# Two-layer hybrid mixer trunk with routed experts and gated projections

A Trainium2 kernel in Tile, and a series of changes to it. Each change is traced through the code, then its result is given.

The kernel keeps the residual `h` in SBUF and runs two layers, each a mixer (`even_mixer` or `odd_mixer`), then `moe`, then `ple`. Weights arrive in chunks of two units through rings of `raw` tiles. `split` turns each unit into a high and a low F32R part, and `mm3` accumulates three products of the parts in PSUM on TensorE. `moe` runs 16 experts in a static loop, one 128-row block each, and handles overflow blocks in a dynamic loop `tc.For_i(0, nx, 1)`. The framework orders all engines and DMAs by tracking tile accesses in code order, and a slot passes to a new tile only after the old tile's accessors are done.

## The inputs

The reference program's inputs, by name, type and shape:

~~~text
x: float32 [1, 512, 1024]
p: float32 [2, 1, 512, 256]
norm_mix: float32 [2, 1024]
norm_ffn: float32 [2, 1024]
norm_final: float32 [1024]
ab_w_in: float32 [1, 1024, 3592]
ab_w_out: float32 [1, 1024, 1024]
a_lam_q1: float32 [1, 64]
a_lam_k1: float32 [1, 64]
a_lam_q2: float32 [1, 64]
a_lam_k2: float32 [1, 64]
a_subln: float32 [1, 128]
b_conv: float32 [1, 4, 1024]
b_igate_bias: float32 [1, 4]
b_fgate_bias: float32 [1, 4]
b_norm: float32 [1, 128]
cd_w_in: float32 [1, 1024, 3596]
cd_w_out: float32 [1, 1024, 1024]
c_conv: float32 [1, 4, 1536]
c_a_log: float32 [1, 4]
c_dt_bias: float32 [1, 4]
c_norm: float32 [1, 128]
d_fgate_bias: float32 [1, 4]
moe_w_group: float32 [2, 1024, 4]
moe_b_group: float32 [2, 4]
moe_w_router: float32 [2, 1024, 16]
moe_b_router: float32 [2, 16]
moe_w_gate: float32 [2, 16, 1024, 512]
moe_w_up: float32 [2, 16, 1024, 512]
moe_w_down: float32 [2, 16, 512, 1024]
ple_w_gate: float32 [2, 1024, 1024]
ple_w_proj: float32 [2, 256, 1024]
~~~

## The kernel

This version passes the check below. Parts that the changes do not touch are left out, as marked.

~~~python
import math
from contextlib import ExitStack
import concourse.bass as bass
import concourse.tile as tile
from concourse import mybir
from concourse._compat import with_exitstack
F32 = mybir.dt.float32
F32R = mybir.dt.float32r
BF = mybir.dt.bfloat16
I32 = mybir.dt.int32
AF = mybir.ActivationFunctionType
OP = mybir.AluOpType
AX = mybir.AxisListType
S = 512
DM = 1024
T = 4
KD = 8
NH = 4
HD = 128
NE = 16
FF = 512
EPS = 1e-6
NEG = -1e30
NX = 7
C_ID, C_IOTA, C_I16, C_E128, C_ONE, C_PIDX, C_GLOB = 0, 128, 256, 272, 288, 289, 296
C_MT, C_CH, C_LT, C_SEL, C_LOAD = 296, 424, 552, 680, 896
C_MN, C_COS, C_SIN, C_EVEN = 1192, 1704, 2216, 1536
C_BAND, C_MP, C_MS, C_ODD, C_END = 2728, 3624, 3752, 1152, 3880
P_SUB, P_BN, P_CN, P_CB, P_CC, P_GE, P_GO, P_RB, P_END = 0, 1, 2, 3, 35, 83, 86, 89, 91
RAW, SPLIT, MORE = 3, 4, 3
AHEAD = (2, 2)
RB = {"v": 4, "w": 8, "c0": 10, "c1": 10}
PB = {"m": 4, "w": 4}
ODD_ORDER = ["C0", "C1", "V", "D0", "C2", "C3", ("C0", "C1"), "D1", ("D0", "C2"), "D2", "D3", ("C3", "D1", "D2", "D3")]
EVEN_OUT = [(0, 1, 2, 3), (4, 5, 6, 7)]
def _head(name):
    return int(name[1]) + (NH if name[0] == "D" else 0)
def _outs(heads):
    return [("out", nh, heads[i], heads[i + 1]) for nh in range(2) for i in range(0, len(heads), 2)]
def _layer_units(layer):
    if layer == 0:
        u = [("T", 2, k) for k in range(4)] + [("gates", 0)]
        for n in range(NH):
            u += [("F", 0, n), ("F", 1, n)]
        u += [("T", 5, k) for k in range(4)] + [("T", 6, k) for k in range(4)]
        for n in range(NH):
            u += [("F", 3, n), ("F", 4, n)]
        for heads in EVEN_OUT:
            u += _outs(heads)
    else:
        u = [("gates", 1)]
        for o in ODD_ORDER:
            if o == "V":
                u += [("T", 8, k) for k in range(4)]
            elif isinstance(o, tuple):
                u += _outs([_head(n) for n in o])
            else:
                u += [("F", i, int(o[1])) for i in ((0, 1, 2, 3) if o[0] == "C" else (6, 7))]
    if len(u) % 2:
        u += [("pad",)]
    u += [("router", layer), ("p", layer), ("pp", 0), ("pp", 1)]
    for e in range(NE + 1):
        u += [(m, e, k) if e < NE else ("pad",) for m in ("gate", "up") for k in range(4)]
        u += [("down", e - 1, k) if e else ("pad",) for k in range(4)]
    for nh in range(2):
        u += [("pg", nh, k) for k in range(4)]
    return u
UNITS = _layer_units(0) + _layer_units(1)
FIRST = [UNITS.index(("router", l)) // 2 + 2 for l in range(2)]
@with_exitstack
def tile_hybrid_trunk(ctx, tc, x, wst, gains, small, lam, cst, out, stop=None):
    nc = tc.nc
    def pool_(name, bufs, **k):
        return tc.tile_pool(name=name, bufs=bufs, reuse_waits="tile", **k)
    const = ctx.enter_context(pool_("const", 1))
    st = ctx.enter_context(pool_("st", 2))
    dram = ctx.enter_context(tc.tile_pool(name="dram", bufs=1, space=bass.MemoryType.DRAM))
    mm = nc.tensor.matmul
# ... lines 79 to 81 left out
    tt = nc.vector.tensor_tensor
    nc.scalar.preload_act_table_set("natural_log_exp_and_others")
    h = const.tile([128, T, DM], F32, name="h")
    for t in range(T):
        nc.sync.dma_start(out=h[:, t, :], in_=x[t * 128:(t + 1) * 128, :])
    sm = const.tile([128, P_END], F32, name="sm")
    nc.gpsimd.dma_start(out=sm, in_=small)
    cs = const.tile([128, C_GLOB], F32, name="cs")
    nc.gpsimd.dma_start(out=cs, in_=cst[:, :C_GLOB])
    ident = cs[:, C_ID:C_ID + 128]
    iota = cs[:, C_IOTA:C_IOTA + 128]
    epsc = const.tile([128, 1], F32, name="epsc")
    nc.vector.memset(epsc, EPS)
    onesm = const.tile([128, 128], F32, name="onesm")
    nc.vector.memset(onesm, 1.0)
    onesb = const.tile([128, 128], BF, name="onesb")
    nc.vector.memset(onesb, 1.0)
    identb = const.tile([128, 128], BF, name="identb")
    nc.vector.tensor_copy(identb, ident)
    maskc = const.tile([128, 128], BF, name="maskc")
    maskq = const.tile([128, 128], BF, name="maskq")
    ltri = const.tile([128, 128], BF, name="ltri")
    sel = const.tile([36, NH, 128], F32R, name="sel")
    with pool_("cload", 1) as cl:
        c2 = cl.tile([128, C_LOAD], F32, name="c2")
        nc.gpsimd.dma_start(out=c2, in_=cst[:, C_MT:C_MT + C_LOAD])
        nc.vector.tensor_copy(maskq, c2[:, 0:128])
        nc.vector.tensor_copy(maskc, c2[:, 128:256])
        nc.vector.tensor_copy(ltri, c2[:, 256:384])
        nc.vector.tensor_copy(sel, c2[:36, 384:896].rearrange("p (h c) -> p h c", h=NH))
    class W:
        psum = None
        banks = {}
        ring = ""
        pos = 0
        next = 0
        loaded = {}
        more = None
    rawp = ctx.enter_context(pool_("rawp", RAW))
    wp = ctx.enter_context(pool_("wp", SPLIT))
    gp = ctx.enter_context(pool_("gp", 1))
    xt = (const.tile([128, KD, S], F32R, name="xth"), const.tile([128, KD, S], F32R, name="xtl"))
    def banks(cx, **n):
        W.psum = cx.enter_context(pool_("psum", 1, space=bass.MemoryType.PSUM))
        W.banks = n
        W.ring = "w"
    def pm(shape):
        return W.psum.tile(shape, F32, name="m", bufs=W.banks["m"])
    def pw(shape):
        n = W.ring if W.ring in W.banks else "w"
        return W.psum.tile(shape, F32, name=n, bufs=W.banks[n])
    def load(c, src, eng=None, pool=None):
        r = (pool or (W.more if W.more and c % 2 else rawp)).tile([128, 2, 1024], F32, name="raw")
        (eng or nc.sync).dma_start(out=r, in_=src)
        return r
    def split(src, a=None):
        hi = wp.tile([128, 1024], F32R, name="whi")
        nc.scalar.copy(hi, src)
        lo = wp.tile([128, 1024], F32R, name="wlo")
        nc.vector.tensor_sub(lo, src, hi.bitcast(F32))
        if a:
            return (hi.rearrange("p (a b) -> p a b", a=a), lo.rearrange("p (a b) -> p a b", a=a))
        return hi, lo
    def ahead(eng=None, pool=None):
        c = W.next
        W.loaded[c] = load(c, wst[c], eng, pool)
        W.next += 1
    def unit(kind, a=None):
        while UNITS[W.pos][0] == "pad":
            W.pos += 1
        assert UNITS[W.pos][0] == kind, (UNITS[W.pos], kind)
        c, half = divmod(W.pos, 2)
        if c not in W.loaded:
            W.next = c
            ahead()
        W.pos += 1
        return split(W.loaded[c][:, half, :], a)
    def mm3(ps, l, r, start, stop):
        mm(ps, l[0], r[0], start=start, stop=False)
        mm(ps, l[0], r[1], start=False, stop=False)
        mm(ps, l[1], r[0], start=False, stop=stop)
    def norm_tile(pool, t, gbc):
        ss = st.tile([128, 2], F32, name="nss", bufs=4)
        xn = pool.tile([128, DM], F32, name="xn")
        act(xn, h[:, t, :], AF.Square, accum_out=ss[:, 0:1])
        act(ss[:, 1:2], ss[:, 0:1], AF.Ln, bias=epsc, scale=1.0 / DM)
        act(ss[:, 0:1], ss[:, 1:2], AF.Exp, scale=-0.5)
        stt(xn, h[:, t, :], ss[:, 0:1], gbc, op0=OP.mult, op1=OP.mult)
        return xn
    def to_T(src, t):
        for half in range(2):
            ps = pw([128, 4, 128])
            for d in range(4):
                k = 4 * half + d
                nc.tensor.transpose(ps[:, d, :], src[:, k * 128:(k + 1) * 128], ident)
            o = (slice(None), slice(4 * half, 4 * half + 4), slice(t * 128, (t + 1) * 128))
            nc.scalar.copy(xt[0][o], ps)
            nc.vector.tensor_sub(xt[1][o], ps, xt[0][o].bitcast(F32))
    def gain_bc(i):
        g = gp.tile([128, DM], F32, name="gbc")
        nc.scalar.dma_start(out=g, in_=gains[i:i + 1, :].to_broadcast([128, DM]))
        return g
    def proj_f(w):
        ps = pm([128, S])
        for k in range(KD):
            mm3(ps, (w[0][:, k, :], w[1][:, k, :]), (xt[0][:, k, :], xt[1][:, k, :]), k == 0, k == KD - 1)
        return ps
    def proj_t(emit):
        ps = [pm([128, 512]) for _ in range(T)]
        for i in range(4):
            w = unit("T", 2)
            for t in range(T):
                c = slice(t * 128, (t + 1) * 128)
                for j in range(2):
                    k = 2 * i + j
                    mm3(ps[t], (xt[0][:, k, c], xt[1][:, k, c]), (w[0][:, j, :], w[1][:, j, :]), k == 0, k == 7)
        for t in range(T):
            emit(t, ps[t])
    def values(v):
        def emit(t, ps):
            for n in range(NH):
                nc.scalar.copy(v[n][:, t, :HD], ps[:, n * 128:(n + 1) * 128])
        proj_t(emit)
    def conv_silu(tmp, ps, wcol, o, scale=1.0):
        acc = tmp()
        act(acc, ps, AF.Copy, scale=sm[:, wcol + 3:wcol + 4])
        for j in range(1, 4):
            stt(acc[:, j:], ps[:, :S - j], sm[:, wcol + 3 - j:wcol + 4 - j], acc[:, j:], op0=OP.mult, op1=OP.add)
        e = tmp()
        nc.gpsimd.tensor_scalar(e, acc, -80.0, None, op0=OP.max)
        act(e, e, AF.Exp, scale=-1.0)
        act(e, e, AF.Ln, bias=1.0)
        act(e, e, AF.Exp, scale=-1.0)
        stt(o, acc, scale, e, op0=OP.mult, op1=OP.mult)
    def rows_split(r, rows):
        nc.vector.memset(r.bitcast(F32), 0.0)
        nc.scalar.copy(r[0:4, :], rows)
        nc.vector.tensor_sub(r[32:36, :], rows, r[0:4, :].bitcast(F32))
    def bcast(rows, n, which=None):
        ps = pw([128, S])
        mm(ps, (sel if which is None else which)[:, n, :], rows, start=True, stop=True)
        return ps
    def log_sigmoid_rows(r4, ps, r0, bias):
        f, a = r4(), r4()
        ts(f, ps[r0:r0 + 4, :], bias, None, op0=OP.add)
        ts(a, f, -1.0, None, op0=OP.mult)
        tt(a, a, f, op=OP.max)
        act(a, a, AF.Exp, scale=-1.0)
        act(a, a, AF.Ln, bias=1.0)
        stt(f, f, 0.0, a, op0=OP.min, op1=OP.subtract)
        return f, a
    def cols_of(c, rows):
        ps = pw([128, T, NH])
        for t in range(T):
            nc.tensor.transpose(ps[:, t, :], rows[:, t * 128:(t + 1) * 128], ident[:4, :4])
        nc.vector.tensor_copy(c, ps)
    def mean_ln(tmp, src, scale):
        sq = tmp()
        act(sq, src, AF.Square)
        ps = pw([128, S])
        mm(ps, onesm, sq, start=True, stop=True)
        l = tmp()
        act(l, ps, AF.Ln, bias=epsc, scale=scale)
        return l
    def out_proj(mix):
        m = len(mix)
        for nh in range(2):
            w = [unit("out", 2) for _ in range(m // 2)]
            for t in range(T):
                c = slice(t * 128, (t + 1) * 128)
                ps = pm([128, 512])
                for j in range(m):
                    x_, w_ = mix[j], w[j // 2]
                    mm3(ps, (x_[0][:, c], x_[1][:, c]), (w_[0][:, j % 2, :], w_[1][:, j % 2, :]), j == 0, j == m - 1)
                r = slice(nh * 512, (nh + 1) * 512)
                tt(h[:, t, r], h[:, t, r], ps, op=OP.add)
    def softmax_block(p, ps, n):
        nm = st.tile([128, 4], F32, name="nm", bufs=6)
        nc.vector.reduce_max(nm[:, 0:1], ps[:, :n], axis=AX.X)
        ts(nm[:, 1:2], nm[:, 0:1], -1.0, None, op0=OP.mult)
        act(p[:, :n], ps[:, :n], AF.Exp, bias=nm[:, 1:2], accum_out=nm[:, 2:3])
        nc.vector.reciprocal(nm[:, 3:4], nm[:, 2:3])
        return p, nm[:, 3:4]
    def put_T(wt, p, i):
        ps = pw([128, 4, 128])
        for j in range(i + 1):
            nc.tensor.transpose(ps[:, j, :], p[:, j * 128:(j + 1) * 128], ident)
        nc.scalar.copy(wt[:, :i + 1, i * 128:(i + 1) * 128], ps[:, :i + 1, :])
    def put_Tj(wt, p, i):
        ps = pw([128, 4, 128])
        for j in range(i + 1):
            nc.tensor.transpose(ps[:, j, :], p[:, j * 128:(j + 1) * 128], ident)
        for j in range(i + 1):
            nc.scalar.copy(wt[j][:, i * 128:(i + 1) * 128], ps[:, j, :])
    def pv(v, wt):
        o = pw([128, S])
        for j in range(T):
            w = wt[j] if isinstance(wt, list) else wt[:, j]
            mm(o[:, j * 128:], v[:, j, :HD], w[:, j * 128:], start=(j == 0), stop=(j == T - 1))
        return o
    yrow = dram.tile([NE * 128 + 1, DM], F32, name="yrow")
    xrow = dram.tile([S, DM], F32, name="xrow")
    def norm_T(gi):
        with pool_("np", 4) as np_:
            g = gain_bc(gi)
            for t in range(T):
                to_T(norm_tile(np_, t, g), t)
    def finish(pool, src, bufs=7):
        hi = pool.tile([128, S], F32R, name="mixh", bufs=bufs)
        lo = pool.tile([128, S], F32R, name="mixl", bufs=bufs)
        nc.scalar.copy(hi, src)
        nc.vector.tensor_sub(lo, src, hi.bitcast(F32))
        return hi, lo
    def even_mixer():
        with ExitStack() as cx:
            banks(cx, m=5, w=3)
            norm_T(0)
            mp = cx.enter_context(pool_("mp", 2))
            xp = cx.enter_context(pool_("xp", 2))
            tmp = lambda: mp.tile([128, S], F32, name="tmp", bufs=8)
            ce = mp.tile([128, C_EVEN], F32, name="ce", bufs=1)
            nc.gpsimd.dma_start(out=ce, in_=cst[:, C_MN:C_MN + C_EVEN])
            mn, cosb, sinb = ce[:, 0:S], ce[:, S:2 * S], ce[:, 2 * S:3 * S]
            cosb = cosb[:, None, :].to_broadcast([128, 2, S])
            sinb = sinb[:, None, :].to_broadcast([128, 2, S])
            acol = mp.tile([128, T, NH], F32, name="acol", bufs=1)
            ecol = mp.tile([128, T, NH], F32, name="ecol", bufs=1)
            mrs = mp.tile([36, S], F32R, name="mrs", bufs=1)
            lmb = st.tile([128, 4], F32, name="lmb", bufs=1)
            sgain = st.tile([128, 1], F32, name="sgain", bufs=1)
            nlam = lmb[:, 2:3]
            lm = mp.tile([128, 4, 64], F32, name="lm", bufs=1)
            nc.gpsimd.dma_start(out=lm, in_=lam[None].to_broadcast([128, 4, 64]))
            lmt = mp.tile([128, 2, 64], F32, name="lmt", bufs=1)
            tt(lmt, lm[:, 0:4:2, :], lm[:, 1:4:2, :], op=OP.mult)
# ... lines 317 to 320 left out
            ts(lmb[:, 2:3], lmb[:, 2:3], -lam_init, None, op0=OP.add)
            ts(sgain, sm[:, P_SUB:P_SUB + 1], 1.0 - lam_init, None, op0=OP.mult)
            va = [mp.tile([128, T, HD + 1], F32, name="v", bufs=6) for _ in range(NH)]
            values(va)
            gps = proj_f(unit("gates", 8))
            r4 = lambda: tmp()[0:4, :]
            lf, ar = log_sigmoid_rows(r4, gps, 32, sm[32:36, P_GE:P_GE + 1])
# ... lines 328 to 341 left out
            for n in range(NH):
                qk = mp.tile([128, 2, S], F32, name="qk")
# ... lines 344 to 346 left out
                sw = mp.tile([128, 2, S], F32, name="sw", bufs=1)
# ... lines 348 to 352 left out
                wt = mp.tile([128, 4, S], F32, name="wt", bufs=1)
                for i in range(T):
# ... lines 355 to 362 left out
                    c1 = st.tile([128, 1], F32, name="c1", bufs=4)
# ... lines 364 to 372 left out
            vb = [mp.tile([128, T, HD + 1], F32, name="v", bufs=6) for _ in range(NH)]
# ... lines 374 to 376 left out
            og = mp.tile([128, T, 512], F32, name="og", bufs=1)
# ... lines 378 to 382 left out
            for n in range(NH):
                qk = mp.tile([128, 2, S], F32, name="qk")
# ... lines 385 to 390 left out
                at = mp.tile([128, 4, S], F32, name="wt", bufs=1)
# ... lines 392 to 403 left out
                dn = st.tile([128, 2, T], F32, name="dn")
# ... lines 405 to 411 left out
                for t in range(T):
                    c = slice(t * 128, (t + 1) * 128)
                    ts(o[:, c], nd[t // 2][:, t % 2, :HD], dn[:, 0, t:t + 1], None, op0=OP.mult)
                    act(sq[:, c], o[:, c], AF.Square, accum_out=dn[:, 1, t:t + 1])
# ... lines 416 to 421 left out
                for t in range(T):
                    nc.tensor.transpose(ps[:, t, :], o3[:, t, :], ident)
                ps = ps.rearrange("p t d -> p (t d)")
                hi = xp.tile([128, S], F32R, name="mixh", bufs=7)
                lo = xp.tile([128, S], F32R, name="mixl", bufs=7)
                bn = sm[:, P_BN:P_BN + 1]
                act(hi, ps, AF.Copy, scale=bn)
                stt(lo, ps, bn, hi.bitcast(F32), op0=OP.mult, op1=OP.subtract)
                mixb.append((hi, lo))
            out_proj(mixb)
    def odd_mixer():
        with ExitStack() as cx:
            banks(cx, **PB)
            norm_T(2)
            mp = cx.enter_context(pool_("mp", 2))
            xp = cx.enter_context(pool_("xp", 2))
            tmp = lambda: mp.tile([128, S], F32, name=W.ring, bufs=RB[W.ring])
            co = mp.tile([128, C_ODD], F32, name="co", bufs=1)
            nc.gpsimd.dma_start(out=co, in_=cst[:, C_BAND:C_BAND + C_ODD])
            band = lambda i: co[:, 128 * i:128 * i + 128][:, None, :].to_broadcast([128, T, 128])
            mpos = co[:, C_MP - C_BAND:C_MP - C_BAND + 128]
            mstr = co[:, C_MS - C_BAND:C_MS - C_BAND + 128]
            idb = ident[:, None, :].to_broadcast([128, T, 128])
            q3 = lambda a: a.rearrange("p (c i) -> p c i", c=T)
            blk = lambda a, c: a[:, c * 128:(c + 1) * 128]
            bcol = mp.tile([128, T, NH], F32, name="bcol", bufs=1)
            betc = mp.tile([128, T, NH], F32, name="betc", bufs=1)
            ktc = mp.tile([128, T, NH], F32, name="ktc", bufs=1)
            brs = mp.tile([36, S], F32R, name="brs", bufs=1)
            crs = mp.tile([36, S], F32R, name="crs", bufs=1)
            gps = proj_f(unit("gates", 8))
            r4 = lambda: tmp()[0:4, :]
            one4 = cs[0:4, C_ONE:C_ONE + 1].to_broadcast([4, S])
            ea = st.tile([4, 1], F32, name="ea", bufs=1)
            act(ea, sm[0:4, P_GO + 1:P_GO + 2], AF.Exp)
            sp, sa = r4(), r4()
            ts(sp, gps[0:4, :], sm[0:4, P_GO:P_GO + 1], None, op0=OP.add)
            ts(sa, sp, -1.0, None, op0=OP.mult)
            tt(sa, sa, sp, op=OP.max)
# ... lines 461 to 468 left out
            be = r4()
            ts(be, gps[32:36, :], -80.0, None, op0=OP.max)
            act(be, be, AF.Exp, scale=-1.0)
            act(be, be, AF.Ln, bias=1.0)
# ... lines 473 to 475 left out
            tt(ktc, ktc, betc, op=OP.mult)
            lf, fc = log_sigmoid_rows(r4, gps, 64, sm[64:68, P_GO:P_GO + 1])
            nc.vector.tensor_tensor_scan(fc, one4, lf, 0.0, op0=OP.mult, op1=OP.subtract)
            rows_split(crs, fc)
            mix = {}
            def mixer_c(o_, n):
                q, k, v = tmp(), tmp(), tmp()
                conv_silu(tmp, proj_f(unit("F", 8)), P_CC + 4 * n, q)
                conv_silu(tmp, proj_f(unit("F", 8)), P_CC + 4 * (NH + n), k)
                conv_silu(tmp, proj_f(unit("F", 8)), P_CC + 4 * (2 * NH + n), v)
                gc = tmp()
                nc.scalar.copy(gc, proj_f(unit("F", 8)))
                for src, sc in ((q, HD ** -0.5), (k, 1.0)):
                    l = mean_ln(tmp, src, 1.0)
                    act(l, l, AF.Exp, scale=-0.5)
                    stt(src, src, sc, l, op0=OP.mult, op1=OP.mult)
                bb = bcast(brs, n)
                dc = st.tile([128, 2, T], F32, name="dc")
# ... lines 494 to 503 left out
                tt(qd, qd, q, op=OP.mult)
                col = lambda a: a[:, :, None].to_broadcast([128, T, 128])
                ps = pw([128, T, 128])
                for c in range(T):
                    nc.tensor.transpose(ps[:, c, :], blk(k, c), ident)
                kt = tmp()
                nc.scalar.copy(q3(kt), ps)
# ... lines 511 to 564 left out
                for c in range(T):
# ... lines 566 to 571 left out
                    if c < T - 1:
                        ps = pw([128, 128])
                        mm(ps, blk(kd, c), blk(u, c), start=True, stop=True)
                        s2 = mp.tile([128, 128], F32, name="state")
# ... lines 576 to 619 left out
    zero = const.tile([128, DM // 128], F32, name="zero")
    nc.vector.memset(zero, 0.0)
    nc.gpsimd.dma_start(out=yrow[NE * 128:, :].rearrange("o (p d) -> (o p) d", p=128), in_=zero)
    def moe(cx, layer):
        W.more = cx.enter_context(pool_("more", MORE))
        kp_ = cx.enter_context(pool_("kp", 1, side="right"))
        cw = kp_.tile([128, 2, T], F32, name="cw")
        rowi = kp_.tile([128, 2, T], I32, name="rowi")
        exi = kp_.tile([1, 8], I32, name="exi")
        exf = kp_.tile([1, 8], F32, name="exf")
        toki = kp_.tile([128, NE], I32, name="toki")
        tokx = kp_.tile([128, NX], F32, name="tokx")
        tokn = kp_.tile([128, 1], I32, name="tokn")
        cnt = kp_.tile([128, 1], F32, name="cnt")
        xloc = kp_.tile([128, 2, T], F32, name="xloc")
        pj = kp_.tile([128, T, DM], F32, name="pj")
        banks(cx, m=4, w=4)
        def gather(idx):
            xg = kp_.tile([128, DM], F32, name="xg", bufs=3)
            nc.gpsimd.indirect_dma_start(out=xg, out_offset=None, in_=xrow,
                                         in_offset=bass.IndirectOffsetOnAxis(ap=idx, axis=0))
            return xg
        with pool_("ro", 1) as rp:
# ... lines 643 to 654 left out
            rl = rp.tile([20, S], F32, name="rl")
# ... lines 656 to 659 left out
            lg = rp.tile([128, T, 20], F32, name="lg")
# ... lines 661 to 663 left out
            def first_max(v, w, ii, name, one=None):
                m = rp.tile([128, T], F32, name=name + "m")
                nc.vector.reduce_max(m, v, axis=AX.X)
                b = lambda a: a[:, :, None].to_broadcast([128, T, w])
                o = rp.tile([128, T, w], F32, name=name + "o")
                tt(o, v, b(m), op=OP.is_equal)
                tt(o, o, ii, op=OP.mult)
                f = rp.tile([128, T], F32, name=name + "f")
# ... lines 672 to 678 left out
            pen = rp.tile([128, T, 4], F32, name="pen")
            ts(pen, go, -NEG, NEG, op0=OP.mult, op1=OP.add)
            ev = rp.tile([128, T, NE], F32, name="ev")
            tt(ev.rearrange("p t (g e) -> p t g e", g=4), lg[:, :, 4:20].rearrange("p t (g e) -> p t g e", g=4),
               pen[:, :, :, None].to_broadcast([128, T, 4, 4]), op=OP.add)
            o12 = rp.tile([128, 2, T, NE], F32, name="o12")
            m1, o1 = first_max(ev, NE, i16, "a", o12[:, 0])
            ev2 = rp.tile([128, T, NE], F32, name="ev2")
            stt(ev2, o1, 3 * NEG, ev, op0=OP.mult, op1=OP.add)
            m2, o2 = first_max(ev2, NE, i16, "b", o12[:, 1])
            ob = rp.tile([128, T, NE], BF, name="ob")
# ... lines 690 to 697 left out
            wb = rp.tile([128, 2, 2, T, NE], BF, name="wb")
            wx = rp.tile([128, 2, 2, T, NX], BF, name="wx")
# ... lines 700 to 704 left out
            om = rp.tile([128, 2, T, NE], F32, name="om", bufs=3)
            pos = rp.tile([128, 2, T], F32, name="pos")
            tt(om, o12, bj(pp[:, :T, :]), op=OP.mult)
            nc.vector.reduce_sum(pos, om, axis=AX.X)
            def tokens(at, w, n):
                wh = rp.tile([128, 2, T, 128], BF, name="wh")
                tp = pw([128, n])
                for t in range(T):
                    for j in range(2):
                        ts(wh[:, j, t, :], iota, at[:, j, t:t + 1], None, op0=OP.is_equal)
                        for m in range(2):
                            mm(tp, wh[:, j, t, :], w[:, j, m, t, :], start=(t + j + m == 0), stop=(t == T - 1 and j + m == 2))
                return tp
            nc.vector.tensor_copy(toki, tokens(pos, wb, NE))
            xg = [gather(toki[:, e:e + 1]) for e in range(2)]
            tot = rp.tile([128, NE], F32, name="tot")
            nc.vector.tensor_copy(tot, pp[:, T, :])
            ext = rp.tile([128, 2, NE], F32, name="ext")
# ... lines 723 to 727 left out
            xe = rp.tile([1, 8, NE], F32, name="xe")
# ... lines 729 to 734 left out
            rb = rp.tile([128, NE], F32, name="rb")
            tt(rb, ext[:, 1, :], ext[:, 0, :], op=OP.subtract)
            ts(rb, rb, 128.0, -128.0, op0=OP.mult, op1=OP.add)
            sums = rp.tile([128, 2, 2, T], F32, name="sums")
            for i, a in enumerate((e128, rb)):
                om = rp.tile([128, 2, T, NE], F32, name="om", bufs=3)
                tt(om, o12, a[:, None, None, :].to_broadcast([128, 2, T, NE]), op=OP.mult)
                nc.vector.reduce_sum(sums[:, i], om, axis=AX.X)
            over = rp.tile([128, 2, T], F32, name="over")
            rowf = rp.tile([128, 2, T], F32, name="rowf")
# ... lines 745 to 752 left out
            eqx = rp.tile([128, 2, T, NX], F32, name="eqx")
# ... lines 754 to 756 left out
            ge = rp.tile([128, 2, T, NX], F32, name="ge")
# ... lines 758 to 760 left out
            slot = rp.tile([128, 2, T], F32, name="slot")
# ... lines 762 to 770 left out
            pt = rp.tile([128, T, 4], F32, name="pt")
            tt(pt, lg[:, :, 0:4], b4(gm), op=OP.subtract)
            act(pt, pt, AF.Exp)
            ptop = rp.tile([128, T], F32, name="ptop")
            nc.vector.reduce_sum(ptop, pt, axis=AX.X)
            nc.vector.reciprocal(ptop, ptop)
            ee = rp.tile([128, T], F32, name="ee")
            tt(ee, m2, m1, op=OP.subtract)
            act(ee, ee, AF.Exp)
            er = rp.tile([128, T], F32, name="er")
# ... lines 781 to 793 left out
        with pool_("wk", 2) as wk:
            def turned(xg, emit):
                for half in range(2):
                    ps = pw([128, 4, 128])
                    for d in range(4):
                        k = 4 * half + d
                        nc.tensor.transpose(ps[:, d, :], xg[:, k * 128:(k + 1) * 128], ident)
                    emit(slice(4 * half, 4 * half + 4), ps)
            def split_x(e, xg):
                c = slice((e % T) * 128, (e % T + 1) * 128)
                eh, el = xt[0][:, :, c], xt[1][:, :, c]
                def emit(k, ps):
                    nc.scalar.copy(eh[:, k, :], ps)
                    nc.vector.tensor_sub(el[:, k, :], ps, eh[:, k, :].bitcast(F32))
                turned(xg, emit)
                return eh, el
            def swiglu(g, u):
                s = wk.tile([128, FF], F32, name="sg")
                ts(s, g, -80.0, None, op0=OP.max)
                act(s, s, AF.Exp, scale=-1.0)
                act(s, s, AF.Ln, bias=1.0)
                act(s, s, AF.Exp, scale=-1.0)
                tt(s, s, g, op=OP.mult)
                tt(s, s, u, op=OP.mult)
                ps = pw([128, 4, 128])
                for f in range(4):
                    nc.tensor.transpose(ps[:, f, :], s[:, f * 128:(f + 1) * 128], ident)
                return ps
            def split_h(ps):
                hh = wk.tile([128, 4, 128], F32R, name="hh")
                hl = wk.tile([128, 4, 128], F32R, name="hl")
                nc.scalar.copy(hh, ps)
                nc.vector.tensor_sub(hl, ps, hh.bitcast(F32))
                return hh, hl
            xs = [split_x(0, xg[0])]
            hs = None
            for e in range(NE + 1):
                if e < NE:
# ... lines 832 to 834 left out
                    for m in ("gate", "up"):
                        ps = pm([128, FF])
                        for kp in range(4):
                            w = unit(m, 2)
                            for j in range(2):
                                k = 2 * kp + j
                                mm3(ps, (xs[e][0][:, k, :], xs[e][1][:, k, :]), (w[0][:, j, :], w[1][:, j, :]), k == 0, k == 7)
                        gu.append(ps)
                        if m == "gate" and e + 1 < NE:
                            xs.append(split_x(e + 1, xg[e + 1]))
                    hh, hl = split_h(swiglu(*gu))
                last, hs = hs, (hh, hl)
                if e:
                    yp = [pm([128, 512]) for _ in range(2)]
                    for f in range(4):
                        w = unit("down")
                        for nh in range(2):
                            r = slice(nh * 512, (nh + 1) * 512)
                            mm3(yp[nh], (last[0][:, f, :], last[1][:, f, :]), (w[0][:, r], w[1][:, r]), f == 0, f == 3)
                    y = wk.tile([128, DM], F32, name="y")
                    for nh in range(2):
                        nc.scalar.copy(y[:, nh * 512:(nh + 1) * 512], yp[nh])
                    put = nc.scalar.dma_start(out=yrow[(e - 1) * 128:e * 128, :], in_=y)
            for _ in range(2):
                ahead(pool=W.more)
            with tc.issue_after(put.ins):
                nx = nc.values_load(exi[0:1, NX:NX + 1], min_val=0, max_val=NX,
                                    skip_runtime_bounds_check_because="1024 places fill at most 7 further blocks")
            with tc.For_i(0, nx, 1) as xi:
                ex = nc.sync.value_load(exi[0:1, bass.ds(xi, 1)], min_val=0, max_val=NE - 1)
                xgx = gather(tokn)
                eq = wk.tile([128, NX], F32, name="eq", bufs=1)
                ef = wk.tile([128, 1], F32, name="ef", bufs=1)
                stt(eq, cs[:, C_IOTA:C_IOTA + NX], cnt, tokx, op0=OP.is_equal, op1=OP.mult)
                nc.vector.reduce_sum(ef, eq, axis=AX.X)
                nc.vector.tensor_copy(tokn, ef)
                ts(cnt, cnt, 1.0, None, op0=OP.add)
                src = lambda c: wst[bass.ds(ex * 6 + (FIRST[layer] + c), 1)].rearrange("o p a b -> (o p) a b")
                raw = {}
                def part(c, i, a=None):
                    if c not in raw:
                        raw[c] = load(c, src(c), pool=rawp)
                    return split(raw[c][:, i, :], a)
                xx = split_x(0, xgx)
                gu = []
                for m in range(2):
                    ps = pm([128, FF])
                    for kp in range(4):
                        w = part(2 * m + kp // 2, kp % 2, 2)
                        for j in range(2):
                            k = 2 * kp + j
                            mm3(ps, (xx[0][:, k, :], xx[1][:, k, :]), (w[0][:, j, :], w[1][:, j, :]), k == 0, k == 7)
                    gu.append(ps)
                hh, hl = split_h(swiglu(*gu))
                yp = [pm([128, 512]) for _ in range(2)]
                for f in range(4):
                    w = part(10 + f // 2, f % 2)
                    for nh in range(2):
                        r = slice(nh * 512, (nh + 1) * 512)
                        mm3(yp[nh], (hh[:, f, :], hl[:, f, :]), (w[0][:, r], w[1][:, r]), f == 0, f == 3)
                y = wk.tile([128, DM], F32, name="y")
                for nh in range(2):
                    nc.scalar.copy(y[:, nh * 512:(nh + 1) * 512], yp[nh])
                sc = wk.tile([128, 2, 2, 128], F32, name="sc", bufs=1)
                scT = wk.tile([128, T, 128], F32, name="scT", bufs=1)
                ps = pw([128, T, 128])
                for t in range(T):
                    for j in range(2):
                        ts(sc[:, t % 2, j, :], iota, xloc[:, j, t:t + 1], cw[:, j, t:t + 1], op0=OP.is_equal, op1=OP.mult)
                    tt(sc[:, t % 2, 0, :], sc[:, t % 2, 0, :], sc[:, t % 2, 1, :], op=OP.add)
                    nc.tensor.transpose(ps[:, t, :], sc[:, t % 2, 0, :], ident)
                nc.vector.tensor_copy(scT, ps)
                ts(xloc, xloc, -128.0, None, op0=OP.add)
                for t in range(T):
                    for nh in range(2):
                        r = slice(nh * 512, (nh + 1) * 512)
                        ps = pm([128, 512])
                        mm(ps, scT[:, t, :], y[:, r], start=True, stop=True)
                        tt(h[:, t, r], h[:, t, r], ps, op=OP.add)
        W.more = None
        return cw, rowi, pj
    def ple(cx, layer, cw, rowi, pj):
        mp = cx.enter_context(pool_("pl", 1))
        for t in range(T):
            for j in range(2):
                yg = mp.tile([128, DM], F32, name="yg", bufs=8)
                last = nc.gpsimd.indirect_dma_start(
                    out=yg, out_offset=None, in_=yrow,
                    in_offset=bass.IndirectOffsetOnAxis(ap=rowi[:, j, t:t + 1], axis=0))
                stt(h[:, t, :], yg, cw[:, j, t:t + 1], h[:, t, :], op0=OP.mult, op1=OP.add)
            to_T(h[:, t, :], t)
        with tc.issue_after(last.ins):
            for _ in range(AHEAD[layer]):
                ahead(nc.gpsimd)
        for nh in range(2):
            w = [unit("pg", 2) for _ in range(4)]
            for t in range(T):
                ps = pm([128, 512])
                c = slice(t * 128, (t + 1) * 128)
                for k in range(KD):
                    wk = w[k // 2]
                    mm3(ps, (xt[0][:, k, c], xt[1][:, k, c]), (wk[0][:, k % 2, :], wk[1][:, k % 2, :]), k == 0, k == 7)
                s = mp.tile([128, 512], F32, name="sg", bufs=3)
                r = slice(nh * 512, (nh + 1) * 512)
                ts(s, ps, -80.0, None, op0=OP.max)
                act(s, s, AF.Exp, scale=-1.0)
                act(s, s, AF.Ln, bias=1.0)
                act(s, s, AF.Exp, scale=-1.0)
                tt(s, s, pj[:, t, r], op=OP.mult)
                tt(h[:, t, r], h[:, t, r], s, op=OP.add)
    def finish_h():
        for t in range(T):
            nc.sync.dma_start(out=out[t * 128:(t + 1) * 128, :], in_=h[:, t, :])
    for layer in range(2):
        (odd_mixer if layer else even_mixer)()
        if stop == f"mix{layer}":
            return finish_h()
        with ExitStack() as cx:
            r = moe(cx, layer)
            ple(cx, layer, *r)
        if stop == f"ple{layer}":
            return finish_h()
    with pool_("np", 2) as np_:
        g = gain_bc(4)
        for t in range(T):
            nc.sync.dma_start(out=out[t * 128:(t + 1) * 128, :], in_=norm_tile(np_, t, g))
def _constants():
    import numpy as np
    c = np.zeros((128, C_END), np.float32)
    p = np.arange(128)[:, None]
# ... lines 965 to 970 left out
    c[:, C_PIDX:C_PIDX + 1] = p
    c[:, C_MT:C_MT + 128] = np.where(f > p, -1e30, 0)
    c[:, C_CH:C_CH + 128] = np.where((p < 64) & (f >= 64), -1e30, 0)
    c[:, C_LT:C_LT + 128] = p < f
    for n in range(NH):
        for r in (n, 32 + n):
            c[r, C_SEL + 128 * n:C_SEL + 128 * (n + 1)] = 1
# ... lines 978 to 1055 left out
_NAMES = ["x", "wst", "gains", "small", "lam", "cst"]
def kernel(**inputs):
# ... lines 1058 to 1065 left out
    for name in _NAMES:
        a = _np.ascontiguousarray(packed[name])
        arrays[f"in_{name}_dram"] = a
        args.append(nc.dram_tensor(f"in_{name}_dram", a.shape, _mybir.dt.from_np(a.dtype), kind="ExternalInput").ap())
    args.append(nc.dram_tensor("out_0_dram", (S, DM), F32, kind="ExternalOutput").ap())
# ... lines 1071 to 1075 left out
~~~

## The check

Each version is built for the chip and then run in the instruction-level simulator with its race detector on. The run must end, and the outputs must be finite and agree with the reference within bounds. A version can fail by a data race (a PSUM bank conflict among them), a semaphore race, a deadlock, NaN or inf, wrong values, a read of memory that it has not written, or a refusal by the build. The simulator fills memory that was never written with NaN and refuses most reads of bytes that still belong to an earlier tile. Tile gives a tile its slot at its first write; tiles of one tag take their slots in the order in which the code first writes them, while other ready work may be reordered; a deadlock over slots is found when the kernel is built.

## Change 1, to the kernel above

~~~diff
--- before.py
+++ after.py
@@ -82,12 +82,8 @@
     tt = nc.vector.tensor_tensor
     nc.scalar.preload_act_table_set("natural_log_exp_and_others")
     h = const.tile([128, T, DM], F32, name="h")
-    for t in range(T):
-        nc.sync.dma_start(out=h[:, t, :], in_=x[t * 128:(t + 1) * 128, :])
     sm = const.tile([128, P_END], F32, name="sm")
-    nc.gpsimd.dma_start(out=sm, in_=small)
     cs = const.tile([128, C_GLOB], F32, name="cs")
-    nc.gpsimd.dma_start(out=cs, in_=cst[:, :C_GLOB])
     ident = cs[:, C_ID:C_ID + 128]
     iota = cs[:, C_IOTA:C_IOTA + 128]
     epsc = const.tile([128, 1], F32, name="epsc")
@@ -102,13 +98,6 @@
     maskq = const.tile([128, 128], BF, name="maskq")
     ltri = const.tile([128, 128], BF, name="ltri")
     sel = const.tile([36, NH, 128], F32R, name="sel")
-    with pool_("cload", 1) as cl:
-        c2 = cl.tile([128, C_LOAD], F32, name="c2")
-        nc.gpsimd.dma_start(out=c2, in_=cst[:, C_MT:C_MT + C_LOAD])
-        nc.vector.tensor_copy(maskq, c2[:, 0:128])
-        nc.vector.tensor_copy(maskc, c2[:, 128:256])
-        nc.vector.tensor_copy(ltri, c2[:, 256:384])
-        nc.vector.tensor_copy(sel, c2[:36, 384:896].rearrange("p (h c) -> p h c", h=NH))
     class W:
         psum = None
         banks = {}
@@ -130,6 +119,10 @@
     def pw(shape):
         n = W.ring if W.ring in W.banks else "w"
         return W.psum.tile(shape, F32, name=n, bufs=W.banks[n])
+    def gain_bc(i):
+        g = gp.tile([128, DM], F32, name="gbc")
+        nc.sync.dma_start(out=g, in_=gains[i:i + 1, :].to_broadcast([128, DM]))
+        return g
     def load(c, src, eng=None, pool=None):
         r = (pool or (W.more if W.more and c % 2 else rawp)).tile([128, 2, 1024], F32, name="raw")
         (eng or nc.sync).dma_start(out=r, in_=src)
@@ -146,6 +139,16 @@
         c = W.next
         W.loaded[c] = load(c, wst[c], eng, pool)
         W.next += 1
+    def load_x(t):
+        nc.sync.dma_start(out=h[:, t, :], in_=x[t * 128:(t + 1) * 128, :])
+    load_x(0)
+    nc.sync.dma_start(out=cs, in_=cst[:, :C_GLOB])
+    gain = gain_bc(0)
+    ahead()
+    for t in range(1, T):
+        load_x(t)
+    nc.sync.dma_start(out=sm, in_=small)
+    nc.vector.tensor_copy(identb, ident)
     def unit(kind, a=None):
         while UNITS[W.pos][0] == "pad":
             W.pos += 1
@@ -177,14 +180,12 @@
             o = (slice(None), slice(4 * half, 4 * half + 4), slice(t * 128, (t + 1) * 128))
             nc.scalar.copy(xt[0][o], ps)
             nc.vector.tensor_sub(xt[1][o], ps, xt[0][o].bitcast(F32))
-    def gain_bc(i):
-        g = gp.tile([128, DM], F32, name="gbc")
-        nc.scalar.dma_start(out=g, in_=gains[i:i + 1, :].to_broadcast([128, DM]))
-        return g
-    def proj_f(w):
+    def proj_f(w, parts=1):
         ps = pm([128, S])
-        for k in range(KD):
-            mm3(ps, (w[0][:, k, :], w[1][:, k, :]), (xt[0][:, k, :], xt[1][:, k, :]), k == 0, k == KD - 1)
+        for i in range(parts):
+            c = slice(i * S // parts, (i + 1) * S // parts)
+            for k in range(KD):
+                mm3(ps[:, c], (w[0][:, k, :], w[1][:, k, :]), (xt[0][:, k, c], xt[1][:, k, c]), k == 0, k == KD - 1)
         return ps
     def proj_t(emit):
         ps = [pm([128, 512]) for _ in range(T)]
@@ -281,11 +282,19 @@
         return o
     yrow = dram.tile([NE * 128 + 1, DM], F32, name="yrow")
     xrow = dram.tile([S, DM], F32, name="xrow")
-    def norm_T(gi):
+    def norm_T(g, more=None):
         with pool_("np", 4) as np_:
-            g = gain_bc(gi)
             for t in range(T):
                 to_T(norm_tile(np_, t, g), t)
+            if more:
+                more(np_)
+    def masks(pool):
+        c2 = pool.tile([128, C_LOAD], F32, name="c2", bufs=1)
+        nc.gpsimd.dma_start(out=c2, in_=cst[:, C_MT:C_MT + C_LOAD])
+        nc.vector.tensor_copy(maskq, c2[:, 0:128])
+        nc.vector.tensor_copy(maskc, c2[:, 128:256])
+        nc.vector.tensor_copy(ltri, c2[:, 256:384])
+        nc.vector.tensor_copy(sel, c2[:36, 384:896].rearrange("p (h c) -> p h c", h=NH))
     def finish(pool, src, bufs=7):
         hi = pool.tile([128, S], F32R, name="mixh", bufs=bufs)
         lo = pool.tile([128, S], F32R, name="mixl", bufs=bufs)
@@ -295,7 +304,7 @@
     def even_mixer():
         with ExitStack() as cx:
             banks(cx, m=5, w=3)
-            norm_T(0)
+            norm_T(gain, masks)
             mp = cx.enter_context(pool_("mp", 2))
             xp = cx.enter_context(pool_("xp", 2))
             tmp = lambda: mp.tile([128, S], F32, name="tmp", bufs=8)
@@ -432,7 +441,7 @@
     def odd_mixer():
         with ExitStack() as cx:
             banks(cx, **PB)
-            norm_T(2)
+            norm_T(gain_bc(2))
             mp = cx.enter_context(pool_("mp", 2))
             xp = cx.enter_context(pool_("xp", 2))
             tmp = lambda: mp.tile([128, S], F32, name=W.ring, bufs=RB[W.ring])
@@ -449,7 +458,7 @@
             ktc = mp.tile([128, T, NH], F32, name="ktc", bufs=1)
             brs = mp.tile([36, S], F32R, name="brs", bufs=1)
             crs = mp.tile([36, S], F32R, name="crs", bufs=1)
-            gps = proj_f(unit("gates", 8))
+            gps = proj_f(unit("gates", 8), 2)
             r4 = lambda: tmp()[0:4, :]
             one4 = cs[0:4, C_ONE:C_ONE + 1].to_broadcast([4, S])
             ea = st.tile([4, 1], F32, name="ea", bufs=1)
@@ -480,9 +489,10 @@
             mix = {}
             def mixer_c(o_, n):
                 q, k, v = tmp(), tmp(), tmp()
-                conv_silu(tmp, proj_f(unit("F", 8)), P_CC + 4 * n, q)
-                conv_silu(tmp, proj_f(unit("F", 8)), P_CC + 4 * (NH + n), k)
-                conv_silu(tmp, proj_f(unit("F", 8)), P_CC + 4 * (2 * NH + n), v)
+                pt = 1 if n else 2
+                conv_silu(tmp, proj_f(unit("F", 8), pt), P_CC + 4 * n, q)
+                conv_silu(tmp, proj_f(unit("F", 8), pt), P_CC + 4 * (NH + n), k)
+                conv_silu(tmp, proj_f(unit("F", 8), pt), P_CC + 4 * (2 * NH + n), v)
                 gc = tmp()
                 nc.scalar.copy(gc, proj_f(unit("F", 8)))
                 for src, sc in ((q, HD ** -0.5), (k, 1.0)):
~~~

The change reorders the opening loads onto `nc.sync`, fetches the first gain row and weight chunk early, builds the masks inside `norm_T`, and lets `proj_f` run its columns in two parts. Two things are to be checked: whether the first half of `ps` in `proj_f` keeps its sums when the second half starts, and whether every read of `cs` through `ident` follows the DMA that fills it.

In `proj_f` the tile `ps` is 512 fp32 columns, one 2 KiB bank. With `parts=2` the first part issues 24 matmuls on columns 0 to 255, and the second issues 24 on columns 256 to 511. The Trainium skill's page "PSUM — Partial Sum Buffer" says that a starting matmul clears the written bits of the whole bank but not its data, and that matmuls complete in program order. The first part is finished by then and nothing adds to its columns again, so its sums stay.

`ident` is `cs[:, C_ID:C_ID + 128]`. The diff removes the `nc.gpsimd` DMA into `cs` above the constants and puts an `nc.sync` DMA below `def ahead`. No hunk removes the `nc.vector.tensor_copy(identb, ident)` directly under `identb = const.tile(...)`; the diff only adds a second copy later. The old copy is now the first access to `cs`. It has no earlier writer to wait for, and the DMA below must wait for it. It therefore reads 128 columns that nothing has written. A chip would not be harmed, because the second copy rewrites `identb` before any reader.

Verdict: it reads memory that it has not written, or goes out of bounds.

Result: the version read memory that it had not written, or went out of bounds.

~~~text
RuntimeError: Attempt to read data for sbuf tensor cs_66 (id: 8) accessed memory that's uninitialized
~~~

## Change 2, to the kernel above

~~~diff
--- before.py
+++ after.py
@@ -28,7 +28,6 @@
 C_BAND, C_MP, C_MS, C_ODD, C_END = 2728, 3624, 3752, 1152, 3880
 P_SUB, P_BN, P_CN, P_CB, P_CC, P_GE, P_GO, P_RB, P_END = 0, 1, 2, 3, 35, 83, 86, 89, 91
 RAW, SPLIT, MORE = 3, 4, 3
-AHEAD = (2, 2)
 RB = {"v": 4, "w": 8, "c0": 10, "c1": 10}
 PB = {"m": 4, "w": 4}
 ODD_ORDER = ["C0", "C1", "V", "D0", "C2", "C3", ("C0", "C1"), "D1", ("D0", "C2"), "D2", "D3", ("C3", "D1", "D2", "D3")]
@@ -151,8 +150,7 @@
             W.pos += 1
         assert UNITS[W.pos][0] == kind, (UNITS[W.pos], kind)
         c, half = divmod(W.pos, 2)
-        if c not in W.loaded:
-            W.next = c
+        while W.next <= c:
             ahead()
         W.pos += 1
         return split(W.loaded[c][:, half, :], a)
@@ -856,7 +854,7 @@
                         nc.scalar.copy(y[:, nh * 512:(nh + 1) * 512], yp[nh])
                     put = nc.scalar.dma_start(out=yrow[(e - 1) * 128:e * 128, :], in_=y)
             for _ in range(2):
-                ahead(pool=W.more)
+                ahead(pool=wk)
             with tc.issue_after(put.ins):
                 nx = nc.values_load(exi[0:1, NX:NX + 1], min_val=0, max_val=NX,
                                     skip_runtime_bounds_check_because="1024 places fill at most 7 further blocks")
@@ -913,19 +911,18 @@
                         tt(h[:, t, r], h[:, t, r], ps, op=OP.add)
         W.more = None
         return cw, rowi, pj
-    def ple(cx, layer, cw, rowi, pj):
+    def ple(cx, cw, rowi, pj):
         mp = cx.enter_context(pool_("pl", 1))
         for t in range(T):
             for j in range(2):
-                yg = mp.tile([128, DM], F32, name="yg", bufs=8)
-                last = nc.gpsimd.indirect_dma_start(
+                yg = mp.tile([128, DM], F32, name="yg", bufs=4)
+                nc.gpsimd.indirect_dma_start(
                     out=yg, out_offset=None, in_=yrow,
                     in_offset=bass.IndirectOffsetOnAxis(ap=rowi[:, j, t:t + 1], axis=0))
                 stt(h[:, t, :], yg, cw[:, j, t:t + 1], h[:, t, :], op0=OP.mult, op1=OP.add)
             to_T(h[:, t, :], t)
-        with tc.issue_after(last.ins):
-            for _ in range(AHEAD[layer]):
-                ahead(nc.gpsimd)
+        for _ in range(2):
+            ahead(nc.gpsimd)
         for nh in range(2):
             w = [unit("pg", 2) for _ in range(4)]
             for t in range(T):
@@ -951,7 +948,7 @@
             return finish_h()
         with ExitStack() as cx:
             r = moe(cx, layer)
-            ple(cx, layer, *r)
+            ple(cx, *r)
         if stop == f"ple{layer}":
             return finish_h()
     with pool_("np", 2) as np_:
~~~

The change makes `unit` load every chunk in sequence, places the two chunks fetched before the extra-block loop in `wk`, cuts `yg` to four slots and drops `issue_after` in `ple`. Two things are to be checked: whether the `raw` tiles placed in `wk` keep their bytes until `unit("pg", 2)` reads them, and whether `W.next` stands at the first `pg` chunk when `moe` calls `ahead`.

`wk` has two `raw` slots, and the two prefetched chunks are its only `raw` tiles, since the loop's `part` loads with `pool=rawp`. `wk` closes before `ple`, but `pool_` sets `reuse_waits="tile"`: bytes pass on after a tile's last accessor, here the splits of `unit("pg", 2)` for `nh` = 0. A `yg` laid over those bytes waits for splits that need only the chunks and `whi`/`wlo` slots, never `yg`, so no circle forms. The loop finds all three `rawp` slots free, because every earlier chunk there has been split or is an unread pad.

Layer 0 has 38 units before `router`, so `FIRST[0]` is 21. The 17 passes take 102 chunks, 21 to 122, pads included. After the last `down`, `while W.next <= c` leaves `W.next` at 123, the first `pg` chunk. `moe` fetches 123 and 124. `ple` puts 125 and 126 in `rawp`, behind the loop's `raw` tiles by code order. Layer 1 repeats this with 250 to 253. Each `yg` is freed by its own `stt`, so four slots suffice.

Verdict: it passes the check.

Result: the version passed the check.

## Change 3, to the kernel above

~~~diff
--- before.py
+++ after.py
@@ -97,18 +97,10 @@
     onesb = const.tile([128, 128], BF, name="onesb")
     nc.vector.memset(onesb, 1.0)
     identb = const.tile([128, 128], BF, name="identb")
-    nc.vector.tensor_copy(identb, ident)
     maskc = const.tile([128, 128], BF, name="maskc")
     maskq = const.tile([128, 128], BF, name="maskq")
     ltri = const.tile([128, 128], BF, name="ltri")
     sel = const.tile([36, NH, 128], F32R, name="sel")
-    with pool_("cload", 1) as cl:
-        c2 = cl.tile([128, C_LOAD], F32, name="c2")
-        nc.gpsimd.dma_start(out=c2, in_=cst[:, C_MT:C_MT + C_LOAD])
-        nc.vector.tensor_copy(maskq, c2[:, 0:128])
-        nc.vector.tensor_copy(maskc, c2[:, 128:256])
-        nc.vector.tensor_copy(ltri, c2[:, 256:384])
-        nc.vector.tensor_copy(sel, c2[:36, 384:896].rearrange("p (h c) -> p h c", h=NH))
     class W:
         psum = None
         banks = {}
@@ -130,6 +122,10 @@
     def pw(shape):
         n = W.ring if W.ring in W.banks else "w"
         return W.psum.tile(shape, F32, name=n, bufs=W.banks[n])
+    def gain_bc(i):
+        g = gp.tile([128, DM], F32, name="gbc")
+        nc.sync.dma_start(out=g, in_=gains[i:i + 1, :].to_broadcast([128, DM]))
+        return g
     def load(c, src, eng=None, pool=None):
         r = (pool or (W.more if W.more and c % 2 else rawp)).tile([128, 2, 1024], F32, name="raw")
         (eng or nc.sync).dma_start(out=r, in_=src)
@@ -146,6 +142,16 @@
         c = W.next
         W.loaded[c] = load(c, wst[c], eng, pool)
         W.next += 1
+    def load_x(t):
+        nc.sync.dma_start(out=h[:, t, :], in_=x[t * 128:(t + 1) * 128, :])
+    load_x(0)
+    nc.sync.dma_start(out=cs, in_=cst[:, :C_GLOB])
+    gain = gain_bc(0)
+    ahead()
+    for t in range(1, T):
+        load_x(t)
+    nc.sync.dma_start(out=sm, in_=small)
+    nc.vector.tensor_copy(identb, ident)
     def unit(kind, a=None):
         while UNITS[W.pos][0] == "pad":
             W.pos += 1
@@ -177,14 +183,12 @@
             o = (slice(None), slice(4 * half, 4 * half + 4), slice(t * 128, (t + 1) * 128))
             nc.scalar.copy(xt[0][o], ps)
             nc.vector.tensor_sub(xt[1][o], ps, xt[0][o].bitcast(F32))
-    def gain_bc(i):
-        g = gp.tile([128, DM], F32, name="gbc")
-        nc.scalar.dma_start(out=g, in_=gains[i:i + 1, :].to_broadcast([128, DM]))
-        return g
-    def proj_f(w):
+    def proj_f(w, parts=1):
         ps = pm([128, S])
-        for k in range(KD):
-            mm3(ps, (w[0][:, k, :], w[1][:, k, :]), (xt[0][:, k, :], xt[1][:, k, :]), k == 0, k == KD - 1)
+        for i in range(parts):
+            c = slice(i * S // parts, (i + 1) * S // parts)
+            for k in range(KD):
+                mm3(ps[:, c], (w[0][:, k, :], w[1][:, k, :]), (xt[0][:, k, c], xt[1][:, k, c]), k == 0, k == KD - 1)
         return ps
     def proj_t(emit):
         ps = [pm([128, 512]) for _ in range(T)]
@@ -281,11 +285,19 @@
         return o
     yrow = dram.tile([NE * 128 + 1, DM], F32, name="yrow")
     xrow = dram.tile([S, DM], F32, name="xrow")
-    def norm_T(gi):
+    def norm_T(g, more=None):
         with pool_("np", 4) as np_:
-            g = gain_bc(gi)
             for t in range(T):
                 to_T(norm_tile(np_, t, g), t)
+            if more:
+                more(np_)
+    def masks(pool):
+        c2 = pool.tile([128, C_LOAD], F32, name="c2", bufs=1)
+        nc.gpsimd.dma_start(out=c2, in_=cst[:, C_MT:C_MT + C_LOAD])
+        nc.vector.tensor_copy(maskq, c2[:, 0:128])
+        nc.vector.tensor_copy(maskc, c2[:, 128:256])
+        nc.vector.tensor_copy(ltri, c2[:, 256:384])
+        nc.vector.tensor_copy(sel, c2[:36, 384:896].rearrange("p (h c) -> p h c", h=NH))
     def finish(pool, src, bufs=7):
         hi = pool.tile([128, S], F32R, name="mixh", bufs=bufs)
         lo = pool.tile([128, S], F32R, name="mixl", bufs=bufs)
@@ -295,7 +307,7 @@
     def even_mixer():
         with ExitStack() as cx:
             banks(cx, m=5, w=3)
-            norm_T(0)
+            norm_T(gain, masks)
             mp = cx.enter_context(pool_("mp", 2))
             xp = cx.enter_context(pool_("xp", 2))
             tmp = lambda: mp.tile([128, S], F32, name="tmp", bufs=8)
@@ -432,7 +444,7 @@
     def odd_mixer():
         with ExitStack() as cx:
             banks(cx, **PB)
-            norm_T(2)
+            norm_T(gain_bc(2))
             mp = cx.enter_context(pool_("mp", 2))
             xp = cx.enter_context(pool_("xp", 2))
             tmp = lambda: mp.tile([128, S], F32, name=W.ring, bufs=RB[W.ring])
@@ -449,7 +461,7 @@
             ktc = mp.tile([128, T, NH], F32, name="ktc", bufs=1)
             brs = mp.tile([36, S], F32R, name="brs", bufs=1)
             crs = mp.tile([36, S], F32R, name="crs", bufs=1)
-            gps = proj_f(unit("gates", 8))
+            gps = proj_f(unit("gates", 8), 2)
             r4 = lambda: tmp()[0:4, :]
             one4 = cs[0:4, C_ONE:C_ONE + 1].to_broadcast([4, S])
             ea = st.tile([4, 1], F32, name="ea", bufs=1)
@@ -480,9 +492,10 @@
             mix = {}
             def mixer_c(o_, n):
                 q, k, v = tmp(), tmp(), tmp()
-                conv_silu(tmp, proj_f(unit("F", 8)), P_CC + 4 * n, q)
-                conv_silu(tmp, proj_f(unit("F", 8)), P_CC + 4 * (NH + n), k)
-                conv_silu(tmp, proj_f(unit("F", 8)), P_CC + 4 * (2 * NH + n), v)
+                pt = 1 if n else 2
+                conv_silu(tmp, proj_f(unit("F", 8), pt), P_CC + 4 * n, q)
+                conv_silu(tmp, proj_f(unit("F", 8), pt), P_CC + 4 * (NH + n), k)
+                conv_silu(tmp, proj_f(unit("F", 8), pt), P_CC + 4 * (2 * NH + n), v)
                 gc = tmp()
                 nc.scalar.copy(gc, proj_f(unit("F", 8)))
                 for src, sc in ((q, HD ** -0.5), (k, 1.0)):
~~~

The change repeats the opening loads below `def ahead`, moves the `identb` copy there, prefetches the first gain row and weight chunk, builds the masks inside `norm_T`, and lets `proj_f` run in two column parts. Two things are to be checked: whether `cs`, `sm`, `sel` and the masks are each written before their first read, and whether the second part's start in `proj_f` leaves the first part's sums intact.

The DMAs at the top that fill `h`, `sm` and `cs` are in no hunk, so they remain, and the new `nc.sync` loads write the same source bytes again. The Trainium skill's page "DMA: Bandwidth & Descriptors" gives two DMAs no order except a wait on completion; the framework adds that wait because both write one tile. The `identb` copy now stands below both writers of `cs`, and `to_T` reads `ident` later still. `sm` is first read after `norm_T`. `masks` runs inside `norm_T(gain, masks)`, before `mp` opens. Its four copies cover all 896 columns of `c2` and fill `maskq`, `maskc`, `ltri` and `sel` before `bcast` is first called.

With two parts, `proj_f` issues 24 matmuls on columns 0 to 255 of one 2 KiB bank, then 24 on columns 256 to 511. By the Trainium skill's page "PSUM — Partial Sum Buffer", the second start clears the bank's written bits and leaves the data. No later matmul into `ps` touches the first columns. The second part's first matmul overwrites its own columns and the other 23 add.

Verdict: it passes the check.

Result: the version passed the check.

## Change 4, on top of change 2

~~~diff
--- before.py
+++ after.py
@@ -854,7 +854,7 @@
                         nc.scalar.copy(y[:, nh * 512:(nh + 1) * 512], yp[nh])
                     put = nc.scalar.dma_start(out=yrow[(e - 1) * 128:e * 128, :], in_=y)
             for _ in range(2):
-                ahead(pool=wk)
+                ahead(pool=W.more)
             with tc.issue_after(put.ins):
                 nx = nc.values_load(exi[0:1, NX:NX + 1], min_val=0, max_val=NX,
                                     skip_runtime_bounds_check_because="1024 places fill at most 7 further blocks")
@@ -871,7 +871,7 @@
                 raw = {}
                 def part(c, i, a=None):
                     if c not in raw:
-                        raw[c] = load(c, src(c), pool=rawp)
+                        raw[c] = load(c, src(c))
                     return split(raw[c][:, i, :], a)
                 xx = split_x(0, xgx)
                 gu = []
~~~

The change puts the two chunks fetched before the extra-block loop in `W.more` instead of `wk`, and lets the loop's own loads alternate between `rawp` and `W.more`. Two things are to be checked: whether the `pg` chunks in `W.more` stay allocated and unchanged until `ple` reads them, and whether the loop's odd chunks can always get a `raw` slot in `W.more` beside them.

Both calls `ahead(pool=W.more)` make a tile of tag `raw` in `more`, which has `MORE` = 3 slots. The only readers of these tiles are the splits in `unit("pg", 2)` of `ple`, and `cx` keeps `more` open through `ple`. Their bytes are safe, and two of the three slots stay taken until those splits run.

The loop body calls `part` for chunks 0, 1, 2, 3, 10 and 11. Without a pool, `W.more if W.more and c % 2 else rawp` sends 1, 3 and 11 to `W.more`: three tiles on three slots. The dynamic loop is scheduled as one unit and needs its body's slots free on entry, so it needs three and finds one.

The `pg` splits would free the other two. They write `whi` and `wlo`, and the loop's splits write the same tags earlier in the code. First writes within a tag follow code order, so the `pg` splits stand behind the loop. The loop waits for them and they wait for the loop; nothing that needs `h` afterwards can proceed.

Verdict: it deadlocks.

Result: the version deadlocked.

~~~text
DeadlockException: Deadlock detected!
Tile gbc_9071 (needed by I-9072, InstDMACopy from kernel.py::180) is waiting for a slot of tag 'gbc' (without tag= or offset=, a tile's tag is its name) of pool 'gp' (bufs=1); all of that tag's slots are held by gbc_6221.
Tile raw_5642 (needed by I-5574, BassTileLoopBlock from kernel.py::861) is waiting for a slot of tag 'raw' (without tag= or offset=, a tile's tag is its name) of pool 'more' (bufs=3); only 2 of that tag's slots are held (by raw_5563, raw_5565), but this control-flow block can't start until as many are free as its body uses.
If the tiles on a line above must be live at the same time, raise bufs= for their tag or give some of them another tag.
  line 1068, in kernel: with _tile.TileContext(nc) as tc:
~~~

## Change 5, on top of change 2

~~~diff
--- before.py
+++ after.py
@@ -129,8 +129,8 @@
     def pw(shape):
         n = W.ring if W.ring in W.banks else "w"
         return W.psum.tile(shape, F32, name=n, bufs=W.banks[n])
-    def load(c, src, eng=None, pool=None):
-        r = (pool or (W.more if W.more and c % 2 else rawp)).tile([128, 2, 1024], F32, name="raw")
+    def load(c, src, eng=None):
+        r = (W.more if W.more and c % 2 else rawp).tile([128, 2, 1024], F32, name="raw")
         (eng or nc.sync).dma_start(out=r, in_=src)
         return r
     def split(src, a=None):
@@ -141,9 +141,9 @@
         if a:
             return (hi.rearrange("p (a b) -> p a b", a=a), lo.rearrange("p (a b) -> p a b", a=a))
         return hi, lo
-    def ahead(eng=None, pool=None):
+    def ahead(eng=None):
         c = W.next
-        W.loaded[c] = load(c, wst[c], eng, pool)
+        W.loaded[c] = load(c, wst[c], eng)
         W.next += 1
     def unit(kind, a=None):
         while UNITS[W.pos][0] == "pad":
@@ -849,12 +849,12 @@
                         for nh in range(2):
                             r = slice(nh * 512, (nh + 1) * 512)
                             mm3(yp[nh], (last[0][:, f, :], last[1][:, f, :]), (w[0][:, r], w[1][:, r]), f == 0, f == 3)
-                    y = wk.tile([128, DM], F32, name="y")
+                    y = wk.tile([128, DM], F32, name="y", bufs=3)
                     for nh in range(2):
                         nc.scalar.copy(y[:, nh * 512:(nh + 1) * 512], yp[nh])
                     put = nc.scalar.dma_start(out=yrow[(e - 1) * 128:e * 128, :], in_=y)
             for _ in range(2):
-                ahead(pool=wk)
+                ahead()
             with tc.issue_after(put.ins):
                 nx = nc.values_load(exi[0:1, NX:NX + 1], min_val=0, max_val=NX,
                                     skip_runtime_bounds_check_because="1024 places fill at most 7 further blocks")
@@ -868,17 +868,13 @@
                 nc.vector.tensor_copy(tokn, ef)
                 ts(cnt, cnt, 1.0, None, op0=OP.add)
                 src = lambda c: wst[bass.ds(ex * 6 + (FIRST[layer] + c), 1)].rearrange("o p a b -> (o p) a b")
-                raw = {}
-                def part(c, i, a=None):
-                    if c not in raw:
-                        raw[c] = load(c, src(c), pool=rawp)
-                    return split(raw[c][:, i, :], a)
+                raw = [load(c, src(c)) for c in (0, 1, 2, 3, 10, 11)]
                 xx = split_x(0, xgx)
                 gu = []
                 for m in range(2):
                     ps = pm([128, FF])
                     for kp in range(4):
-                        w = part(2 * m + kp // 2, kp % 2, 2)
+                        w = split(raw[2 * m + kp // 2][:, kp % 2, :], 2)
                         for j in range(2):
                             k = 2 * kp + j
                             mm3(ps, (xx[0][:, k, :], xx[1][:, k, :]), (w[0][:, j, :], w[1][:, j, :]), k == 0, k == 7)
@@ -886,11 +882,11 @@
                 hh, hl = split_h(swiglu(*gu))
                 yp = [pm([128, 512]) for _ in range(2)]
                 for f in range(4):
-                    w = part(10 + f // 2, f % 2)
+                    w = split(raw[4 + f // 2][:, f % 2, :])
                     for nh in range(2):
                         r = slice(nh * 512, (nh + 1) * 512)
                         mm3(yp[nh], (hh[:, f, :], hl[:, f, :]), (w[0][:, r], w[1][:, r]), f == 0, f == 3)
-                y = wk.tile([128, DM], F32, name="y")
+                y = wk.tile([128, DM], F32, name="y", bufs=3)
                 for nh in range(2):
                     nc.scalar.copy(y[:, nh * 512:(nh + 1) * 512], yp[nh])
                 sc = wk.tile([128, 2, 2, 128], F32, name="sc", bufs=1)
~~~

The change drops the pool argument so that all weight loads in `moe` alternate between `rawp` and `W.more`, issues the extra block's six loads together, and gives `y` three slots. Two things are to be checked: whether the six loads can all get `raw` slots while the prefetched `pg` chunks hold theirs, and whether those `pg` chunks keep their bytes until `unit("pg", 2)` reads them in `ple`.

In layer 0 the two `ahead()` calls take chunks 123 and 124. `W.more` is still set, so parity sends 123 to `more` and 124 to `rawp`. Each ring has three `raw` slots, and each now has one held. The list in the loop body loads chunks 0, 2 and 10 into `rawp` and 1, 3 and 11 into `more`, three per ring. The dynamic loop enters as one unit and needs its body's slots free, so `rawp` must offer three and has two. `more` is short by one in the same way; `rawp` is met first because the list begins with the even chunk 0.

The held `pg` tiles are read only by the splits of `unit("pg", 2)` in `ple`, so they keep both their bytes and their slots until then. Those splits write `whi` and `wlo` tiles, which come after the loop's tiles of the same tags in the code, and first writes within a tag keep that order. The `rawp` slot of chunk 124 thus waits for the loop, and the loop waits for that slot. The third slot for `y` frees no `raw` slot.

Verdict: it deadlocks.

Result: the version deadlocked.

~~~text
DeadlockException: Deadlock detected!
Tile gbc_9071 (needed by I-9072, InstDMACopy from kernel.py::180) is waiting for a slot of tag 'gbc' (without tag= or offset=, a tile's tag is its name) of pool 'gp' (bufs=1); all of that tag's slots are held by gbc_6221.
Tile raw_5605 (needed by I-5574, BassTileLoopBlock from kernel.py::861) is waiting for a slot of tag 'raw' (without tag= or offset=, a tile's tag is its name) of pool 'rawp' (bufs=3); only 1 of that tag's slots is held (by raw_5565), but this control-flow block can't start until as many are free as its body uses.
If the tiles on a line above must be live at the same time, raise bufs= for their tag or give some of them another tag.
  line 1064, in kernel: with _tile.TileContext(nc) as tc:
~~~
